# A change to a kernel

A Trainium2 kernel in raw Bass. Each change is traced through the code before it is run; then its result is given, and at the end why.

## The inputs

From the reference program:

~~~python
D_MODEL = 1024
BATCH = 1
SEQ = 256
DEPTH = 1
CONV_CH = D_MODEL // 2
CONV_K = 31
CONV_GROUPS = 8
POOL_CH = D_MODEL // 2
POOL_WINDOWS = (2, 4, 8, 16)
N_POOL_GROUPS = len(POOL_WINDOWS)
POOL_GROUP_CH = POOL_CH // N_POOL_GROUPS
POOL_GROUP_OUT = D_MODEL // N_POOL_GROUPS
N_BRANCH = 2
COL_A_VAL = CONV_CH
COL_A_GATE = 2 * CONV_CH
COL_POOL = 2 * CONV_CH + POOL_CH
COL_GATE_A = COL_POOL + D_MODEL
IN_COLS = COL_POOL + N_BRANCH * D_MODEL
D_FF = ((8 * D_MODEL // 3 + 127) // 128) * 128
FFN_K = 3
ALPHA = (2.0 * DEPTH) ** 0.25
BETA = (8.0 * DEPTH) ** -0.25
LN_EPS = 1e-5
N_MOD = 6
DEPTH_2 = 2
N_MIXERS = 3
GDN_DK = 128
GDN_DV = 128
GDN_HEADS = D_MODEL // GDN_DK
GDN_CONV = 4
GDN_CHUNK = 64
GDN_QK = GDN_HEADS * GDN_DK
GDN_V = GDN_HEADS * GDN_DV
GDN_IN = 2 * GDN_QK + 2 * GDN_V + 2 * GDN_HEADS
MOBA_DH = 128
MOBA_HEADS = D_MODEL // MOBA_DH
MOBA_BLOCK = 256
MOBA_TOPK = 3
MOBA_QBLOCK = 16
ROPE_THETA = 500000.0
ROPE_DIMS = MOBA_DH // 4
RET_DK = 256
def setup_inputs(seed=0):
    out = dict(first_inputs(seed))
    for name, value in second_inputs(seed + 1).items():
        if name != "x":
            out[name + "_2"] = value
    return out
def setup_inputs(seed=0):
    import zlib
    import numpy as np
    out = dict(_drawn_inputs(seed))
    spreads = {}
    factors = {'b_ada': 8.0,
     'b_dw_a': 8.0,
     'ln_a_g': 8.0,
     'ln_a_b': 49.013,
     'pool_scale': 8.0,
     'b_dw_f': 8.0,
     'a_norm_g_2': 22.712}
    for name, (base, spread) in spreads.items():
        noise = np.random.default_rng([zlib.crc32(name.encode()), seed]).standard_normal(out[name].shape)
        drawn = base * np.exp(spread * noise) if base else spread * noise
        out[name] = jnp.asarray(drawn.astype(out[name].dtype))
    for name, factor in factors.items():
        out[name] = (out[name] * factor).astype(out[name].dtype)
    return out
~~~

## The kernel

This version passes the check below. Parts that the changes do not touch are left out, as marked.

~~~python
from contextlib import ExitStack
import numpy as np
import concourse.bass as bass
from concourse import mybir
F = mybir.dt.float32
FR = mybir.dt.float32r
ALU = mybir.AluOpType
ACT = mybir.ActivationFunctionType
AX = mybir.AxisListType
P = 128
S = 256
D = 1024
NC = D // P
FF = 22
# ... lines 15 to 19 left out
RAW = 11
# ... lines 21 to 49 left out
ATT_BANK = {what: 4 + i % 4 for i, what in enumerate(ATT)}
ATT_OUT = {"tile": lambda n: ("qk_out", n), "s": lambda n: ("smax", (n, 1)), "t": lambda n: ("probT", n),
           "a": lambda n: ("att_lo", n)}
ATT_FREE = {what: ATT_OUT[ATT[i - 4][0]](ATT[i - 4][1]) for i, what in enumerate(ATT) if i > 3}
# ... lines 54 to 56 left out
def stream_plan():
# ... lines 58 to 81 left out
    for i, u in enumerate(w):
# ... lines 83 to 89 left out
PLAN = stream_plan()
UNITS = [u for u in PLAN if u[0] != "ada"]
UNIT = {u: j for j, u in enumerate(UNITS)}
PLACE = [i for i, u in enumerate(PLAN) if u[0] != "ada"]
# ... lines 94 to 107 left out
def delta_order(do):
# ... lines 109 to 170 left out
    tile(16, [step, then("state", 0)], [step])
    tile(17, [step, then("carry", 0)], [step, then("vturn", 1), then("vturn", 3)])
    tile(18, [step, then("solve", 2)], [step])
    tile(19, [then("qk", 0)], [then("solve", 1)])
    tile(20, [then("qsum", 0)], [then("state", 1), then("qk", 1)])
    tile(21, [then("o", 0)], [then("carry", 1), then("qsum", 1), then("gsq", 0)])
    tile(22, [then("o", 1), then("gsq", 1), then("gate", 0, 1)])
    tile(23, [then("qk", 2), then("solve", 3)], [then("gturn", 0), then("gturn", 1), then("qsum", 2)])
    do["last"]()
    do["gout"](0)
    do["qk"](3)
    do["o"](2)
    do["gout"](1)
    do["qsum"](3)
    do["gsq"](2)
    do["gate"](2)
    do["gout"](2)
    do["o"](3)
    do["gturn"](2)
    do["gsq"](3)
    do["gate"](3)
    do["gout"](3)
    do["gout"](4)
    do["gturn"](3)
    for k in range(5, 8):
        do["gout"](k)
SHARED = {"first_norm": ("xbn", "xmv", "xrs", "xstat", "xn_v", "xT_v"), "first_act": ("silu_c", "xsd", "xn_a", "xT_a"),
          "pool": ("win_sum", "win", "pool_edge", "pool_rest", "mean_pool", "pooled"),
          "softmax": ("smax", "sneg", "psum", "prob"), "rotary": ("rope", "roped"),
          "softplus": ("soft", "gg", "gcum", "nbeg", "sdec"),
          "rule_pe": ("kturn_mm", "kk", "turnT_mm", "P_mm", "T_mm", "TT_mm", "rv_mm", "vn_mm", "state_mm",
                      "carry_mm", "qss_mm", "qk", "o_mm", "gturn_mm"),
# ... lines 203 to 209 stand in the diff
class Marks:
    def __init__(self, make):
        self.make, self.sems, self.place, self.count, self.counting = make, {}, {}, {}, True
    def sem(self, name):
        name = SEM_OF.get(name, name)
        if name not in self.sems:
            self.sems[name] = self.make("s_" + name)
        return self.sems[name]
    def up(self, name, key=0):
        chain = SEM_OF.get(name, name)
        n = self.count[chain] = self.count.get(chain, 0) + 1
        if self.counting:
            assert (name, key) not in self.place, (name, key)
            self.place[name, key] = n
        assert self.place[name, key] == n, (name, key)
        return self.sem(name), 1
    def at(self, name, key=0):
        return self.sem(name), 1 if self.counting else self.place[name, key]
    def ready(self):
        self.count, self.counting = {}, False
class Waits:
    def __init__(self, g):
        self.g, self.passed = g, {}
    def wait_ge(self, sem, value):
        if self.passed.get(sem.name, 0) < value:
            self.passed[sem.name] = value
            self.g.wait_ge(sem, value)
class Counting:
    def wait_ge(self, sem, value):
        return self
    def then_inc(self, sem, value):
        return self
# ... lines 242 to 244 left out
    tensor_reduce = reciprocal = stream_shuffle = tensor_tensor_reduce = memset = dma_start = bn_stats = bn_aggr = matmul
def program(nc, wts, head, vecs, csts, rows, xtok, xT, low_dram, inv_dram, out):
    with ExitStack() as ctx:
# ... lines 248 to 274 left out
        sm = sb("sm", [P, 256])
# ... lines 276 to 278 left out
        bank = [ctx.enter_context(nc.psum_tensor(f"ps{i}", [P, 512], F)) for i in range(8)]
# ... lines 280 to 286 left out
        up, at = marks.up, marks.at
        raws = [sem(f"s_raw{i}") for i in range(RAW)]
        s_vec, s_cst, s_x, s_out, s_first = sem("s_vec"), sem("s_cst"), sem("s_x"), sem("s_out"), sem("s_first")
        s_rows_in = sem("s_rows_in")
# ... lines 291 to 313 left out
        def smv(o, n=2):
            return sm[:, o:o + 8 * n].rearrange("p (c n) -> p c n", c=n)
# ... lines 316 to 327 left out
        tm, tT, rv, vn = groups(B[0]), groups(B[1]), groups(h), groups(vb)
        og = tT
        lm = [Z[:, a:a + 1024].rearrange("p (c i s) -> p c i s", c=2, i=4) for a in (3072, 4096)]
        qsq = crow[:, :].rearrange("p (u i s) -> p u i s", u=2, i=2)
        kss, ks, qss, mo, ocf = (smv(o) for o in (176, 192, 208, 224, 240))
        blk_low, blk_inv = ev[:, 0, :], blk[:, 0, :]
        tm_blk = st[:, 0, :].rearrange("p (n j) -> p n j", n=16)
        blk_of = eps[:, 8:16]
        bm = [blk_low.rearrange("p (j i) -> p i j", j=16), blk_inv.rearrange("p (i j) -> p i j", i=16)]
        def blocks(v, lv, side):
            return v.rearrange("p i (b h m) -> p i b h m", h=2, m=1 << lv)[:, :, :, side, :]
        def two(t, u):
            q, i = u // 2, u % 2 * 2
            return t.rearrange("p (c q) i s -> p c q i s", c=2)[:, :, q, i:i + 2, :]
        def turned_out(nid, k):
            return bank[OUT_BANKS[nid][k // 2]][:, (k % 2) * S:(k % 2) * S + S]
        def tokens_by(v, c, q):
            return v[:, c, 4 * q:4 * q + 4].unsqueeze(2).to_broadcast([P, 4, P])
        def tile_bank(n):
            return 4 + n % 3 if n < 8 else n % 3
        def by_two(b):
            return bank[b][:, :].rearrange("p (c i s) -> p c i s", c=2, i=2)
        zt = B[5][:, :, :].rearrange("p a b -> p (a b)").rearrange("p (c n) -> p c n", c=2)
        ss = Z[:, 3072:4096].rearrange("p (g i s) -> p g i s", g=2, i=4)
        pm = ev[:, :, :].rearrange("p a b -> p (a b)").rearrange("p (g i s) -> p g i s", g=2, i=4)
        qq, kk_, sw = B[2], B[3], B[4]
        pr = B[0][:, :, :].rearrange("p a b -> p (a b)").rearrange("p (h s) -> p h s", h=8)
        p0 = B[1][:, 0:4, :].rearrange("p a b -> p (a b)").rearrange("p (h s) -> p h s", h=8)
        pT3 = B[4][:, :, :].rearrange("p a b -> p (a b)")[:, 0:1536].rearrange("p (h s) -> p h s", h=4)
        stat = smv(176, 8)
        vv = B[5][:, :, :].rearrange("p a b -> p (a b)").rearrange("p (c n) -> p c n", c=2)
        ofin = h[:, :, :].rearrange("p a b -> p (a b)").rearrange("p (c n) -> p c n", c=2)
# ... lines 360 to 365 stand in the diff
        xh = B[5]
        yt = B[2][:, :, :].rearrange("p a b -> p (a b)").rearrange("p (c n) -> p c n", c=2)
        xst, xmv, xrs, xnm = sm[:, 0:24].rearrange("p (c n) -> p c n", c=2), sm[:, 24:28], sm[:, 28:30], sm[:, 30:31]
        POOL_BANKS = (6, 6, 7, 7, 5, 5, 6, 6)
        X1_V, H2_V = (0, 1), (0, 1, 4, 5)
        PE_TAPS = list(range(15, 31))
        TAPS_AT = {n: t for n, t in zip(range(1, 13), (1, 1, 1, 2, 2, 1, 2, 2, 1, 1, 1, 1))}
        def sync(g, s):
            g.dma_start(first[:, :], head).then_inc(s_first, 16)
            for c in range(2):
                g.dma_start(xt[:, c, :], xtok[c]).then_inc(s_xtok[c], 16)
            for i in range(len(PLAN)):
                if i == 32:
                    g.dma_start(vec[:, :], vecs).then_inc(s_vec, 16)
                elif i == 36:
                    g.dma_start(cst[:, :], csts).then_inc(s_cst, 16)
                elif i == 40:
                    g.dma_start(xa[:, :, :], xT).then_inc(s_x, 16)
                if i >= RAW:
                    kind, n = PLAN[i - RAW]
                    if kind == "ada":
                        s.wait_ge(*at("ada", n))
                    else:
                        s.wait_ge(*at("lo", UNIT[kind, n]))
                g.dma_start(raw[:, i % RAW, :], wts[i]).then_inc(raws[i % RAW], 16)
                if PLAN[i] == ("w131", 8):
                    s.wait_ge(*at("scores", 7))
                    g.dma_start(B[2][:, :, :].rearrange("p a b -> p (a b)"), rows).then_inc(s_rows_in, 16)
                if PLAN[i][0] == "gdn" and PLAN[i][1] in DELTA_AT:
                    what, q = DELTA_AT[PLAN[i][1]]
                    if what == "low":
                        s.wait_ge(*at("low", (0, q)))
                        s.wait_ge(*at("low", (1, q)))
                        for b in range(4):
                            d = slice(16 * b, 16 * b + 16)
                            g.dma_start(low_dram[q, :, b].rearrange("n i j -> i n j"),
                                        lm[q][d, :, :, d].rearrange("p c i s -> p (c i) s")).then_inc(s_low[q], 16)
                    elif what == "blk":
                        s.wait_ge(s_low[0], 128)
                        s.wait_ge(s_low[1], 128)
                        g.dma_start(blk_low, low_dram.rearrange("q n b i j -> (q n b) (i j)")).then_inc(s_blk, 16)
                    elif what == "inv":
                        s.wait_ge(*at("inv", 15))
                        g.dma_start(inv_dram.rearrange("q n b i j -> (q n b) (i j)"), blk_inv).then_inc(s_inv, 16)
                    else:
                        s.wait_ge(s_inv, 16)
# ... lines 412 to 418 stand in the diff
        def gpsimd(g, s):
            g.memset(idle[:, :].bitcast(F), 1.0).then_inc(*up("fill", "idle"))
            g.memset(ones[:, 0, :], 1.0 / 1024).then_inc(*up("fill", "1024"))
            g.memset(ones[:, 1, :], 1.0 / 512).then_inc(*up("fill", "512"))
            g.memset(ones[:, 2, :], 1.0).then_inc(*up("fill", "one"))
            g.memset(eps[:, 0:1], LN_EPS).then_inc(*up("fill", "eps"))
            g.memset(eps[:, 2:3], LN_EPS / ALPHA2 ** 2).then_inc(*up("fill", "eps_a"))
# ... lines 426 to 431 stand in the diff
                for _ in range(n):
                    g.matmul(bank[b][:, 0:S], idle[:, 0:P], idle[:, :], start=True, stop=True, skip_group_check=True)
            def three(o, wh, wl, xh, xl, first, last, flip=False):
                for n, (a, b) in enumerate(((wh, xh), (wh, xl), (wl, xh))):
                    l, r = (b, a) if flip else (a, b)
                    m = g.matmul(o, l, r, start=first and n == 0, stop=last and n == 2, skip_group_check=True)
                return m
            def tile(kind, n, b, h_of, free=None):
                j = UNIT[kind, n]
                wh, wl = slot(j)
                if free:
                    s.wait_ge(*free)
                s.wait_ge(*at("lo", j))
                for k in range(8):
                    if h_of in BY_TOKENS:
                        s.wait_ge(*at("hl", (h_of, part_of(k), 0)))
                        s.wait_ge(*at("hl", (h_of, part_of(k), 1)))
                    else:
                        s.wait_ge(*at("hl", (h_of, k)))
                    m = three(bank[b][:, 0:S], wh[:, k * P:k * P + P], wl[:, k * P:k * P + P], hh[:, k, :], hl[:, k, :],
                              k == 0, k == 7)
                m.then_inc(*up("unit", j))
            def first_tiles(units, banks, h_of, frees=()):
                for f in frees:
                    s.wait_ge(*f)
                for k in range(8):
                    s.wait_ge(*at("hl", (h_of, k)))
                    for (kind, n), b in zip(units, banks):
                        j = UNIT[kind, n]
                        wh, wl = slot(j)
                        s.wait_ge(*at("lo", j))
                        m = three(bank[b][:, 0:S], wh[:, k * P:k * P + P], wl[:, k * P:k * P + P], hh[:, k, :],
                                  hl[:, k, :], k == 0, k == 7)
                        if k == 7:
                            m.then_inc(*up("unit", j))
            def rows_in(kind, k, b0, xh, xl, made, first, last, frees=()):
                j = UNIT[kind, k]
                wh, wl = slot(j)
# ... lines 470 to 473 left out
                for n in range(8):
                    m = three(acc(b0, n), wh[:, n * P:n * P + P], wl[:, n * P:n * P + P], xh, xl, first and n % 2 == 0,
                              last)
                    if last and n in (1, 3, 5):
                        m.then_inc(*up("acc", (kind, n // 2)))
                m.then_inc(*up("unit", j))
# ... lines 480 to 520 left out
            for n in range(8):
                if n == 2:
                    j = UNIT["pool", 0]
                    wh, wl = slot(j)
                    s.wait_ge(*at("lo", j))
                    for i in range(8):
                        s.wait_ge(*(at("gate_a", (1, 3, 7)[i // 2]) if i < 6 else at("yb", 1)))
                        s.wait_ge(*at("pooled", i // 2))
                        m = three(acc(POOL_BANKS[i], i % 2), wh[:, i * P:i * P + P], wl[:, i * P:i * P + P], fh[:, i // 2, :],
                                  fl[:, i // 2, :], i % 2 == 0, True)
                        if i % 2:
                            m.then_inc(*(up("unit", j) if i == 7 else up("yb_mm", i)))
# ... lines 533 to 559 left out
                    s.wait_ge(*made(k))
                    for c in range(2):
                        m = g.transpose(bank[TOK_BANKS[nid][2 * c + k // 4]][:, (k % 4) * P:(k % 4) * P + P],
                                        xa[:, k, c * P:c * P + P], ident)
                    if k in (3, 7):
                        m.then_inc(*up("tok_in", (nid, k // 4)))
            def turn_out(nid):
                for half in range(2):
                    for c in range(2):
                        s.wait_ge(*at("norm_a" if half else "norm_v", (nid, c)))
                        for k in range(4 * half, 4 * half + 4):
                            m = g.transpose(turned_out(nid, k)[:, c * P:c * P + P], nt[:, c, k * P:k * P + P], ident)
                    m.then_inc(*up("turned", (nid, half)))
            turn_in("x1", lambda k: at("res", ("x1", k)))
            spin(14, 6)
            turn_out("x1")
            turn_in("h2", lambda k: at("n_v" if k in X1_V else "n_a", ("x1", k)))
            spin(12, 6)
            turn_out("h2")
            R3 = [4, 5, 6, 7]
            def carry_in(y, k, cs=(0, 1)):
                for c in cs:
                    if y in BY_TOKENS:
                        s.wait_ge(*at("n_v" if k < 4 else "n_a", (y, k, c)))
                    else:
                        s.wait_ge(*at("n_v" if k in H2_V else "n_a", (y, k)))
                    g.matmul(bank[2 * c + k // 4][:, (k % 4) * P:(k % 4) * P + P], xa[:, k, c * P:c * P + P], ident,
                             is_transpose=True, start=k % 4 == 0, stop=False, skip_group_check=True)
            def rows_out_of(kind, k, xh, xl, made, cs, last, between=None):
                j = UNIT[kind, k]
                wh, wl = slot(j)
                s.wait_ge(*at("lo", j))
# ... lines 592 to 602 stand in the diff
                    m.then_inc(*up("unit", j))
            def turn_tok(nid, c, frees, halves=(0, 1)):
                for half in halves:
                    s.wait_ge(*at("norm_a" if half else "norm_v", (nid, c)))
                    s.wait_ge(*frees[half])
                    for i in range(4):
                        k = 4 * half + i
                        m = g.transpose(bank[4 + 2 * c + half][:, i * P:i * P + P], nt[:, c, k * P:k * P + P], ident)
                    m.then_inc(*up("turned", (nid, c, half)))
            def tokens_unit(kind, nid, k, c):
                j = UNIT[kind, k]
                wh, wl = slot(j)
                v = slice(c * P, c * P + P)
                s.wait_ge(*at("lo", j))
                s.wait_ge(*at("hl", (nid, part_of(k), c)))
                for n in range(2):
                    m = three(bank[2 * c + n][:, :], wh[:, n * 512:n * 512 + 512], wl[:, n * 512:n * 512 + 512],
                              hh[:, k, v], hl[:, k, v], k == 0, k == 7, flip=True)
                if c:
                    m.then_inc(*up("unit", j))
                elif (kind, k) == ("vt", 7):
                    m.then_inc(*up("tok", kind))
            def absorb(kind, nid, frees):
                turn_tok(nid, 0, frees[0], (1,))
                for k in range(4):
                    tokens_unit(kind, nid, k, 0)
                    if k == 2:
                        turn_tok(nid, 1, frees[1])
                for k in range(4):
                    tokens_unit(kind, nid, k, 1)
            def ffn_tokens(kup, kdown, kr, nid, frees, between=None):
                def down(j, cs):
# ... lines 635 to 694 left out
            def z(k):
                j = UNIT["gz", k]
                wh, wl = slot(j)
# ... lines 698 to 700 left out
                for b in (2, 0, 1, 3):
                    c, n = b // 2, b % 2
                    m = three(bank[b][:, :], wh[:, n * 512:n * 512 + 512], wl[:, n * 512:n * 512 + 512],
# ... lines 704 to 706 left out
                m.then_inc(*up("unit", j))
# ... lines 708 to 728 left out
            def gdn_tile(n, half):
# ... lines 730 to 734 left out
                wh, wl = slot(j)
                s.wait_ge(*(at("z", n % 3) if n in (8, 9, 10) else at("conv4", n - 3)))
                s.wait_ge(*at("lo", j))
                for k in range(4 * half, 4 * half + 4):
                    m = three(bank[tile_bank(n)][:, 0:S], wh[:, k * P:k * P + P], wl[:, k * P:k * P + P], hh[:, k, :],
                              hl[:, k, :], k == 0, k == 7)
                if half:
                    m.then_inc(*up("unit", j))
# ... lines 743 to 850 left out
            delta_order({"z": z, "ba": ba, "soft": nothing, "gsum": gsum, "rows": rows, "decays": nothing, "tile": gdn_tile,
                         "kturn": kturn, "kk": kk, "inv": nothing, "fill": nothing, "turnT": turnT, "level_p": level_p,
                         "level_t": level_t, "vturn": vturn, "solve": solve, "state": state, "carry": carry,
                         "last": residual_in, "qk": qk, "o": o, "gsq": nothing, "gate": nothing, "gturn": gturn, "gout": gout,
# ... lines 855 to 937 left out
            ffn_tokens("w131", "w21", "w13r1", "x5", x5_free)
        def scalar(g, s):
            def high(j):
                if j < len(UNITS):
                    s.wait_ge(*landed(PLACE[j]))
                    if j >= SPLIT:
                        s.wait_ge(*at("unit", j - SPLIT))
# ... lines 945 to 993 left out
            for t in range(4):
                s.wait_ge(*(at("acc", ("ina", t)) if t < 3 else at("unit", UNIT["ina", 7])))
# ... lines 996 to 1001 left out
            for n in range(8):
                if n < 4:
                    s.wait_ge(*(at("acc", ("inb", 2)) if n < 2 else at("unit", UNIT["inb", 7])))
# ... lines 1005 to 1009 left out
                s.wait_ge(*at("unit", UNIT["in", 12 + n]))
                g.activation(ga[:, n, :], bank[[2, 3, 4, 5][n % 4]][:, 0:S], ACT.Sigmoid).then_inc(*up("gate_a", n))
            for n in range(8):
                if n == 2:
                    for i in range(8):
                        s.wait_ge(*(at("unit", UNIT["pool", 0]) if i > 5 else at("yb_mm", i + 1 - i % 2)))
# ... lines 1016 to 1022 left out
                s.wait_ge(*at("unit", UNIT["in", 20 + n]))
# ... lines 1024 to 1032 left out
            for c in range(2):
                s.wait_ge(*at("tmv", ("ya", c)))
                g.activation(frs[:, c, :], fmv[:, c, 1:2], ACT.Sqrt, bias=eps[:, 0:1]).then_inc(*up("tsd", ("ya", c)))
            table(ACT.Silu)
            s.wait_ge(*at("tnm", ("ya", 1)))
            g.activation(yt[:, 1, 0:512], bank[1][:, :], ACT.Identity, scale=frs[:, 1, :],
                         bias=fnm[:, 1, :]).then_inc(*up("norm_a", ("ya", 1)))
            s.wait_ge(*at("turned", ("ya", 1)))
            for k in range(4):
                g.activation(cv[:, k, :], acc(6, k), ACT.Silu, scale=V("ln_a_g", k), bias=V("ln_a_b", k)).then_inc(*up("silu_y", k))
                s.wait_ge(*at("unit", UNIT["in", 27]))
# ... lines 1044 to 1057 left out
            def normed(nid):
                for c in range(2):
                    s.wait_ge(*at("tmv", (nid, c)))
                g.activation(frs, fmv[:, :, 1:2], ACT.Sqrt, bias=eps[:, 0:1]).then_inc(*up("tsd", nid))
                s.wait_ge(*at("tnm", nid))
                for c in range(2):
                    g.activation(nt[:, c, 512:1024], bank[TOK_BANKS[nid][2 * c + 1]][:, :], ACT.Identity, scale=frs[:, c, :],
                                 bias=fnm[:, c, :]).then_inc(*up("norm_a", (nid, c)))
# ... lines 1066 to 1088 left out
            def ffn(kup, kdown, conv):
                for j in range(FF):
                    for half in (0, 1):
# ... lines 1092 to 1094 left out
                        s.wait_ge(*at("unit", UNIT[kup, n]))
# ... lines 1096 to 1108 left out
                    if j >= 4:
                        s.wait_ge(*at("unit", UNIT[kdown, j - 4]))
# ... lines 1111 to 1116 left out
            def norm_tokens(nid, gain, bias, j):
                def deviation(c):
                    s.wait_ge(*at("tmv", (nid, c)))
                    g.activation(frs[:, c, :], fmv[:, c, 1:2], ACT.Sqrt, bias=eps[:, 2:3]).then_inc(*up("tsd", (nid, c)))
                def normed(c):
                    s.wait_ge(*at("tnm", (nid, c)))
                    g.activation(nt[:, c, 512:1024], bank[2 * c + 1][:, :], ACT.Identity, scale=frs[:, c, :],
                                 bias=fnm[:, c, :]).then_inc(*up("norm_a", (nid, c)))
# ... lines 1125 to 1150 left out
            def ffn_tokens(kup, kdown, kr):
                for k in range(8):
                    high(UNIT[kr, k] + AHEAD)
                s.wait_ge(*at("unit", UNIT[kr, 7]))
                for c in range(2):
                    g.activation(half_ev[:, c, :], bank[2 * c][:, :], ACT.Silu).then_inc(*up("f4_gate", (kup, c)))
                for j in range(4, FF):
                    for half in (0, 1):
# ... lines 1159 to 1164 left out
                        s.wait_ge(*at("unit", UNIT[kup, n]))
# ... lines 1166 to 1173 left out
                    s.wait_ge(*at("unit", UNIT[kdown, j - 4]))
# ... lines 1175 to 1187 left out
            def zsilu():
                for b in (2, 0, 1, 3):
                    s.wait_ge(*(at("z_mm", b) if b != 3 else at("unit", UNIT["gz", 7])))
                    g.activation(zt[:, b // 2, b % 2 * 512:b % 2 * 512 + 512], bank[b][:, :],
                                 ACT.Silu).then_inc(*up("z", b))
            def soft(i):
                if i == 0:
# ... lines 1195 to 1197 left out
                    g.activation(sm[:, 80:88], V("a_log", 0, 8), ACT.Exp).then_inc(*up("softe", 1))
# ... lines 1199 to 1228 left out
            def gdn_tile(n, half):
# ... lines 1230 to 1235 left out
                s.wait_ge(*at("unit", UNIT["gdn", t]))
# ... lines 1237 to 1317 left out
            def gturn(u):
# ... lines 1319 to 1321 left out
                if u == 2:
                    s.wait_ge(*at("unit", UNIT["gdn", DELTA_TILES[-1]]))
# ... lines 1324 to 1330 left out
            delta_order({"z": nothing, "ba": nothing, "soft": soft, "gsum": nothing, "rows": rows, "decays": decays,
                         "tile": gdn_tile, "kturn": kturn, "kk": kk, "inv": nothing, "fill": fill, "turnT": turnT,
                         "level_p": level_p, "level_t": level_t, "vturn": vturn, "solve": one_bank, "state": state,
                         "carry": one_bank, "last": lambda: silu(23), "qk": qk, "o": o, "gsq": gsq, "gate": gate,
# ... lines 1335 to 1358 left out
            def apply(hd):
                b = ATT_BANK["a", hd]
                s.wait_ge(*at("applied", hd))
                if hd == 0:
                    s.wait_ge(*at("unit", UNIT["vt", 7]))
                g.activation(hh[:, hd, :], bank[b][:, 0:S], ACT.Copy).then_inc(*up("att_hi", hd))
            for n in range(16):
                high(UNIT["qkv", n] + AHEAD)
                s.wait_ge(*at("unit", UNIT["qkv", n]))
# ... lines 1368 to 1383 left out
            s.wait_ge(*at("tok", "vt"))
# ... lines 1385 to 1400 left out
            ffn_tokens("w131", "w21", "w13r1")
            table(ACT.Sqrt)
            for c in range(2):
                s.wait_ge(*at("fmv", c))
                g.activation(frs[:, c, :], fmv[:, c, 1:2], ACT.Sqrt, bias=eps[:, 2:3]).then_inc(*up("fsd", c))
                s.wait_ge(*at("fnm", c))
                g.activation(ofin[:, c, 512:1024], bank[2 * c + 1][:, :], ACT.Identity, scale=frs[:, c, :],
                             bias=fnm[:, c, :]).then_inc(*up("fa", c))
        def vector(g, s):
            def ada(i):
# ... lines 1411 to 1416 left out
                g.tensor_tensor_reduce(r, r, crow[:, :], 1.0, 0.0, ALU.mult, ALU.add,
                                       mod[:, col:col + 1]).then_inc(*up("ada", n))
                if n < 16 or n % 8 == 7:
# ... lines 1420 to 1422 left out
                    g.scalar_tensor_tensor(out=m, in0=m, scalar=1.0 if name[:2] == "sc" else 0.0,
                                           in1=b_ada[:, a:col + 1], op0=ALU.add, op1=ALU.add).then_inc(*up("mod", key))
# ... lines 1425 to 1432 left out
            def residual_gated(nid, b0, kind, gate, name, n_xs):
                s.wait_ge(*at("mod", name))
                for n in range(8):
                    s.wait_ge(*at("xs", (n_xs, n)))
                    s.wait_ge(*(at("unit", UNIT[kind]) if n > 5 else at("acc", (kind[0], n // 2))))
                    g.scalar_tensor_tensor(out=xa[:, n, :], in0=acc(b0, n), scalar=gate(n), in1=xs[:, n, :], op0=ALU.mult,
                                           op1=ALU.add).then_inc(*up("res", (nid, n)))
            for c in range(2):
                s.wait_ge(*xtok_in[c])
                for i in range(2):
                    g.bn_stats(xst[:, c, 6 * i:6 * i + 6], xt[:, c, 512 * i:512 * i + 512]).then_inc(*up("xbn", (c, i)))
                s.wait_ge(*at("xbn", (c, 1)))
                g.bn_aggr(xmv[:, 2 * c:2 * c + 2], xst[:, c, :].rearrange("p (i n) -> p i n", i=2)).then_inc(*up("xmv", c))
# ... lines 1446 to 1481 left out
            def tap(i):
                for t in range(4):
                    w, src = V("w_dw_a", t * 31 + i), ypad[:, t, 2 + i:2 + i + S]
                    if i == 0:
                        s.wait_ge(*at("ya", t))
                        g.tensor_scalar(cv[:, t, :], src, w, V("b_dw_a", t), ALU.mult, ALU.add).then_inc(*up("tap", (i, t)))
                    else:
                        s.wait_ge(*at("tap", (i - 1, t)))
                        g.scalar_tensor_tensor(out=cv[:, t, :], in0=src, scalar=w, in1=cv[:, t, :], op0=ALU.mult,
                                               op1=ALU.add).then_inc(*up("tap", (i, t)))
            def window(lev):
# ... lines 1493 to 1498 left out
                g.tensor_tensor(dst[:, lev:4, sh:272], src[:, lev:4, sh:272], src[:, lev:4, 0:272 - sh],
                                ALU.add).then_inc(*up("win_sum", lev))
# ... lines 1501 to 1543 left out
            for c in range(2):
                s.wait_ge(*at("ya_tok", c))
                g.bn_stats(fst[:, c, 0:6], bank[c][:, :]).then_inc(*up("tbn", ("ya", c)))
                s.wait_ge(*at("tbn", ("ya", c)))
                g.bn_aggr(fmv[:, c, :], fst[:, c, 0:6].rearrange("p (i n) -> p i n", i=1)).then_inc(*up("tmv", ("ya", c)))
            for c in range(2):
                s.wait_ge(*at("tsd", ("ya", c)))
                g.reciprocal(frs[:, c, :], frs[:, c, :]).then_inc(*up("trs", ("ya", c)))
                s.wait_ge(*at("trs", ("ya", c)))
                if c == 0:
                    g.tensor_scalar(yt[:, 0, 0:512], bank[0][:, :], fmv[:, 0, 0:1], frs[:, 0, :], ALU.subtract,
                                    ALU.mult).then_inc(*up("norm_v", ("ya", 0)))
                else:
                    g.scalar_tensor_tensor(out=fnm[:, 1, :], in0=fmv[:, 1, 0:1], scalar=-1.0, in1=frs[:, 1, :], op0=ALU.mult,
# ... lines 1558 to 1571 left out
            for n in range(8):
                s.wait_ge(*(at("unit", UNIT["pw", 3]) if n > 5 else at("acc", ("pw", n // 2))))
# ... lines 1574 to 1576 left out
                g.tensor_tensor(mg[:, n, :], mg[:, n, :], yb[:, n, :], ALU.add).then_inc(*up("merged", n))
# ... lines 1578 to 1584 left out
            def normed(nid):
                for n in range(2):
                    for c in range(2):
                        s.wait_ge(*at("tok_in", (nid, n)))
                        g.bn_stats(fst[:, c, 6 * n:6 * n + 6], bank[TOK_BANKS[nid][2 * c + n]][:, :]).then_inc(*up("tbn", (nid, c, n)))
                for c in range(2):
                    s.wait_ge(*at("tbn", (nid, c, 1)))
                    g.bn_aggr(fmv[:, c, :], fst[:, c, :].rearrange("p (i n) -> p i n", i=2)).then_inc(*up("tmv", (nid, c)))
                s.wait_ge(*at("tsd", nid))
                g.reciprocal(frs, frs).then_inc(*up("trs", nid))
                s.wait_ge(*at("trs", nid))
                g.scalar_tensor_tensor(out=fnm, in0=fmv[:, :, 0:1], scalar=-1.0, in1=frs, op0=ALU.mult,
                                       op1=ALU.mult).then_inc(*up("tnm", nid))
                for c in range(2):
                    g.tensor_scalar(nt[:, c, 0:512], bank[TOK_BANKS[nid][2 * c]][:, :], fmv[:, c, 0:1], frs[:, c, :], ALU.subtract,
                                    ALU.mult).then_inc(*up("norm_v", (nid, c)))
            def turned_affine(nid, k, gain, bias, o):
                s.wait_ge(*at("turned", (nid, k // 4)))
                g.tensor_scalar(o[:, k, :], turned_out(nid, k), gain(k), bias(k), ALU.mult, ALU.add).then_inc(*up("n_v", (nid, k)))
# ... lines 1604 to 1625 left out
            def ffn(kup, kdown, conv):
                for j in range(FF):
                    for half in (0, 1):
# ... lines 1629 to 1631 left out
                        if conv:
                            s.wait_ge(*at("tap2", t))
                            g.scalar_tensor_tensor(out=e[:, 1:], in0=p[:, 0:S - 1], scalar=V("w_dw_f", n * 3 + 1),
                                                   in1=e[:, 1:], op0=ALU.mult, op1=ALU.add).then_inc(*up("tap1", t))
                            s.wait_ge(*at("tap1", t))
                            g.scalar_tensor_tensor(out=e[:, 2:], in0=p[:, 0:S - 2], scalar=V("w_dw_f", n * 3),
                                                   in1=e[:, 2:], op0=ALU.mult, op1=ALU.add).then_inc(*up("ff_conv", (kup, t)))
# ... lines 1639 to 1650 left out
            def norm_tokens(nid, kind, gain, bias, j):
                def stats(c):
                    s.wait_ge(*(at("unit", UNIT[kind]) if c else at("tok", kind[0])))
                    for n in range(2):
                        g.bn_stats(fst[:, c, 6 * n:6 * n + 6], bank[2 * c + n][:, :]).then_inc(*up("tbn", (nid, c, n)))
                    s.wait_ge(*at("tbn", (nid, c, 1)))
                    g.bn_aggr(fmv[:, c, :], fst[:, c, :].rearrange("p (i n) -> p i n", i=2)).then_inc(*up("tmv", (nid, c)))
                def normed(c):
                    s.wait_ge(*at("tsd", (nid, c)))
                    g.reciprocal(frs[:, c, :], frs[:, c, :]).then_inc(*up("trs", (nid, c)))
                    s.wait_ge(*at("trs", (nid, c)))
                    g.scalar_tensor_tensor(out=fnm[:, c, :], in0=fmv[:, c, 0:1], scalar=-1.0, in1=frs[:, c, :], op0=ALU.mult,
                                           op1=ALU.mult).then_inc(*up("tnm", (nid, c)))
                    g.tensor_scalar(nt[:, c, 0:512], bank[2 * c][:, :], fmv[:, c, 0:1], frs[:, c, :], ALU.subtract,
                                    ALU.mult).then_inc(*up("norm_v", (nid, c)))
                def affine(c, k):
                    s.wait_ge(*at("turned", (nid, c, 0)))
                    g.tensor_scalar(xa[:, k, c * P:c * P + P], bank[4 + 2 * c][:, k * P:k * P + P], gain(k), bias(k), ALU.mult,
                                    ALU.add).then_inc(*up("n_v", (nid, k, c)))
# ... lines 1670 to 1699 left out
            def ffn_tokens(kup, kdown, kr):
                for k in range(8):
                    low(UNIT[kr, k] + AHEAD)
                for c in range(2):
                    s.wait_ge(*at("f4_gate", (kup, c)))
                    s.wait_ge(*at("unit", UNIT[kr, 7]))
# ... lines 1706 to 1735 left out
            def soft(i):
                if i == 0:
                    g.tensor_reduce(blk_of, ident.rearrange("p (b j) -> p b j", b=8), AX.X, ALU.add).then_inc(*up("block_of"))
                    s.wait_ge(*at("beta"))
                    g.tensor_tensor(ax, pba[:, :, 8:16], V("dt", 0, 8).unsqueeze(1).to_broadcast([P, 2, 8]),
                                    ALU.add).then_inc(*up("soft", 0))
# ... lines 1742 to 1744 left out
                    g.scalar_tensor_tensor(out=ex, in0=rl, scalar=-2.0, in1=ax, op0=ALU.mult,
                                           op1=ALU.add).then_inc(*up("soft", 2))
                else:
                    s.wait_ge(*at("softe", 2))
                    g.tensor_tensor(ex, ex, rl, ALU.add).then_inc(*up("soft", 3))
                    s.wait_ge(*at("soft", 3))
                    g.scalar_tensor_tensor(out=gg, in0=ex, scalar=-1.0,
                                           in1=sm[:, 80:88].unsqueeze(1).to_broadcast([P, 2, 8]), op0=ALU.mult,
# ... lines 1753 to 1789 left out
            def last():
                convolve(23)
                low(UNIT["gdn", DELTA_TILES[23]] + AHEAD)
            def convolve(n):
# ... lines 1794 to 1796 left out
                for i in (2, 1, 0):
                    d = 3 - i
                    m = g.scalar_tensor_tensor(out=dst[:, d:], in0=bank[b][:, 0:S - d], scalar=V("a_conv", t * 4 + i),
                                               in1=dst[:, d:], op0=ALU.mult, op1=ALU.add)
# ... lines 1801 to 1803 left out
            def kturn(q):
                take_bank()
                take_bank()
                for c in range(2):
                    s.wait_ge(*at("ksq", (c, q)))
                    g.tensor_reduce(kss[:, c, 4 * q:4 * q + 4], rv[:, 2 * c + q], AX.X, ALU.add).then_inc(*up("kss", (c, q)))
                if q:
                    s.wait_ge(*at("kss", (1, 1)))
                    g.tensor_scalar(ks, kss, NORM_EPS, None, ALU.add).then_inc(*up("ks", 0))
# ... lines 1813 to 1876 left out
            def carry(q):
# ... lines 1878 to 1881 left out
                for i in range(4):
                    hd = 4 * q + i
                    m = g.scalar_tensor_tensor(out=rv[:, 2 + q, i, :], in0=bank[b][:, i * P:i * P + P],
                                               scalar=nbeg[:, 1, hd:hd + 1], in1=rv[:, 2 + q, i, :], op0=ALU.mult,
                                               op1=ALU.add)
# ... lines 1887 to 1895 left out
            def qsum(u):
                b, hs = take_bank() if u == 3 else 3, slice(2 * u, 2 * u + 2)
                s.wait_ge(*at("qss_mm", u))
                g.tensor_scalar(qss[:, :, hs], bank[b][:, 0:4].rearrange("p (c n) -> p c n", c=2), P * NORM_EPS,
                                P * NORM_EPS * NORM_EPS, ALU.mult, ALU.add).then_inc(*up("qss", u))
# ... lines 1901 to 1903 left out
            def gsq(u):
                hs = slice(2 * u, 2 * u + 2)
                s.wait_ge(*at("osq", u))
                g.tensor_reduce(mo[:, :, hs], two(tm, u), AX.X, ALU.add).then_inc(*up("oss", u))
                s.wait_ge(*at("oss", u))
                s.wait_ge(*at("qss", u))
                g.scalar_tensor_tensor(out=mo[:, :, hs], in0=mo[:, :, hs], scalar=1.0 / P, in1=qss[:, :, hs], op0=ALU.mult,
                                       op1=ALU.add).then_inc(*up("orms", u))
# ... lines 1912 to 1936 left out
            delta_order({"z": nothing, "ba": nothing, "soft": soft, "gsum": nothing, "rows": rows, "decays": nothing,
                         "tile": gdn_tile, "kturn": kturn, "kk": kk, "inv": inv, "fill": nothing, "turnT": turnT,
                         "level_p": level_p, "level_t": level_t, "vturn": one_bank, "solve": solve, "state": one_bank,
                         "carry": carry, "last": last, "qk": qk, "o": o, "gsq": gsq, "gate": gate, "gturn": gturn, "gout": gout,
# ... lines 1941 to 1946 left out
            def rope(dst, n):
# ... lines 1948 to 1955 left out
                g.tensor_tensor(x, x, y, ALU.add).then_inc(*up("roped", i))
            def scores(hd):
                b, x = ATT_BANK["s", hd], stat[:, hd, :]
                s.wait_ge(*at("scores", hd))
                g.tensor_tensor_reduce(p0[:, hd, :], bank[b][:, 0:P], C("caus"), 1.0, -3e38, ALU.add, ALU.max,
                                       x[:, 0:1]).then_inc(*up("smax", (hd, 0)))
                g.tensor_tensor_reduce(pr[:, hd, :], bank[b][:, P:3 * P], C("caus0", 0, 256), 1.0, -3e38, ALU.add,
# ... lines 1963 to 1981 left out
                if n in (2, 4, 6, 8):
                    rope(qq, n - 2)
                if n == 10:
                    rope(kk_, 0)
                if n in (12, 14):
                    scores(n - 12)
                    scores(n - 11)
            rope(kk_, 6)
            low(UNIT["vt", 4] + AHEAD)
            scores(4)
            scores(5)
            weights(0)
            weights(1)
            low(UNIT["vt", 5] + AHEAD)
            scores(6)
            scores(7)
            weights(2)
            weights(3)
            low(UNIT["vt", 6] + AHEAD)
            for hd in (4, 5, 6, 7):
                weights(hd)
            s.wait_ge(*at("unit", UNIT["vt", 7]))
            for b in (2, 3):
                g.tensor_scalar(vv[:, 1, (b - 2) * 512:(b - 2) * 512 + 512], bank[b][:, :], 1.0 / ALPHA2, None,
                                ALU.mult).then_inc(*up("v_v", b))
            low(UNIT["vt", 7] + AHEAD)
            apply(0)
            apply(1)
            for k in range(6):
                low(UNIT["bout", k] + AHEAD)
                apply(k + 2)
            norm_tokens("x5", ("bout", 7), veccol("ln1_g_2", 1), veccol("ln1_b_2", 1), UNIT["w13r1", 2])
# ... lines 2014 to 2024 stand in the diff
                                       op0=ALU.subtract, op1=ALU.mult).then_inc(*up("fcent", c))
                s.wait_ge(*at("fsd", c))
                g.reciprocal(frs[:, c, :], frs[:, c, :]).then_inc(*up("frs", c))
                s.wait_ge(*at("frs", c))
                g.scalar_tensor_tensor(out=fnm[:, c, :], in0=fmv[:, c, 0:1], scalar=-1.0, in1=frs[:, c, :], op0=ALU.mult,
# ... lines 2030 to 2040 stand in the diff
        block = ctx.enter_context(nc.Block())
        @block.sync
        def _(g):
            sync(g, Waits(g))
        @block.gpsimd
        def _(g):
            gpsimd(g, Waits(g))
        @block.scalar
        def _(g):
            scalar(g, Waits(g))
        @block.tensor
        def _(g):
            tensor(g, Waits(g))
        @block.vector
        def _(g):
            vector(g, Waits(g))
ADA = [1, 0, 2, 4, 3, 5]
def _constants():
    i = np.arange(P)
    tri = (i[:, None] <= i[None, :]).astype(np.float32)
    caus = np.where(i[None, :] <= i[:, None], 0.0, NEG).astype(np.float32)
    lev = []
    for n in range(4, 7):
        m = 1 << n
        same = (i[:, None] // (2 * m)) == (i[None, :] // (2 * m))
        lev.append((same & ((i[:, None] // m) % 2 == 1) & ((i[None, :] // m) % 2 == 0)).astype(np.float32))
    freq = np.power(np.float32(500000.0), -np.arange(16, dtype=np.float32) / np.float32(16)).astype(np.float32)
    ang = np.arange(S, dtype=np.float32)[None, :] * freq[:, None]
    cos = np.zeros((P, S), np.float32)
    sin = np.zeros((P, S), np.float32)
    cos[0:16] = cos[16:32] = np.cos(ang)
    sin[0:16] = -np.sin(ang)
    sin[16:32] = np.sin(ang)
    cnt = np.concatenate([1.0 / np.minimum(np.arange(16) + 1, w) for w in (2, 4, 8, 16)]).astype(np.float32)
    parts = {"tri": tri, "caus0": np.zeros_like(caus), "caus": caus, "tcaus": np.ascontiguousarray(caus.T),
             "lev": np.concatenate(lev, axis=1), "eye16": np.broadcast_to(np.eye(16, dtype=np.float32).reshape(1, 256), (P, 256)), "cos": cos, "sin": sin,
             "icnt": np.broadcast_to(cnt, (P, 64))}
    return np.ascontiguousarray(np.concatenate([parts[n] for n, _ in CST], axis=1))
def _cols(a):
    return np.asarray(a).reshape(-1, P).T
def _vectors(x):
    taps = lambda w: np.asarray(w).reshape(w.shape[0], -1, P).transpose(2, 1, 0).reshape(P, -1)
    w_in = np.asarray(x["a_w_in_2"])[0]
    parts = {
# ... lines 2085 to 2094 left out
    return np.ascontiguousarray(np.concatenate([parts[n] for n, _ in VEC], axis=1))
# ... lines 2096 to 2100 left out
def _weights(x):
# ... lines 2102 to 2104 left out
    units = {
# ... lines 2106 to 2115 left out
        "w131": _nmaj(g["f_w13_2"][1]), "w21": g["f_w2_2"][1].reshape(FF, P, 1024),
# ... lines 2117 to 2120 left out
def kernel(**inputs):
# ... lines 2122 to 2135 left out
    aps = {k: nc.dram_tensor(k, a.shape, F, kind="ExternalInput").ap() for k, a in arrays.items()}
    out = nc.dram_tensor("out", (1, S, D), F, kind="ExternalOutput").ap()
    between = [nc.dram_tensor(f"between{i}", (2, 8, 8, 16, 16), F, kind="Internal").ap() for i in range(2)]
# ... lines 2139 to 2141 left out
~~~

## The check

Each version is built for the chip and then run in the instruction-level simulator with its race detector on. The run must end, and the outputs must be finite and agree with the reference within bounds. A version can fail by a data race, a semaphore race, a deadlock, NaN or inf, wrong values, a read of memory that it has not written, or a refusal by the build. The simulator fills memory that was never written with NaN and refuses most reads of bytes that still belong to an earlier tile.

## Change 1, to the kernel above

~~~diff
--- before.py
+++ after.py
@@ -203,7 +203,7 @@
           "rule_act": ("ksq", "kd", "klen", "turnT", "rv", "state", "qsq", "osq", "osd", "gh"),
           "rule_dve": ("kss", "ks", "low", "inv", "T", "TT", "P", "wd", "vn", "r1", "qss", "qdec", "attn", "oss", "orms", "ocf",
                        "gated", "gl"), "merge": ("gated_a", "merged", "merged_lo"),
-          "last_norm": ("fbn", "fmv", "fcent", "frs", "fnm", "fgain", "out_tok"), "last_act": ("fsd", "fa"),
+          "last_norm": ("fbn", "fmv", "fcent", "frs", "fnm", "fgain", "out_tok"), "last_pool": ("pgain", "out_pool"), "last_act": ("fsd", "fa"),
           "tok_norm": ("tbn", "tmv", "trs", "tnm", "norm_v"), "tok_act": ("tsd", "norm_a"), "f4_act": ("f4_gate", "f4_hi"),
           "f4_dve": ("f4", "f4_lo")}
 SEM_OF = {e: name for name, events in SHARED.items() for e in events}
@@ -360,6 +360,7 @@
         nt = B[0][:, :, :].rearrange("p a b -> p (a b)").rearrange("p (c n) -> p c n", c=2)
         half_ev = ev[:, :, :].rearrange("p a b -> p (a b)").rearrange("p (c n) -> p c n", c=2)
         row_gb = B[2][:, :, :].rearrange("p a b -> p (a b)").rearrange("p (r n) -> p r n", r=2)
+        lst = sm[:, 32:80].rearrange("p (c n) -> p c n", c=2)
         fst, fmv, frs, fnm = (sm[:, a:b].rearrange("p (c n) -> p c n", c=2) for a, b in ((0, 24), (24, 28), (28, 30), (30, 32)))
         mg, xs, ga, yb = B[1], B[2], B[4], B[5]
         xt = B[4][:, :, :].rearrange("p a b -> p (a b)").rearrange("p (c n) -> p c n", c=2)
@@ -412,7 +413,7 @@
                         g.dma_start(tm_blk, inv_dram.rearrange("q n b i j -> (b i) (q n) j")).then_inc(s_tm, 16)
             for c in range(2):
                 for n in range(2):
-                    s.wait_ge(*at("out_tok", (c, n)))
+                    s.wait_ge(*(at("out_tok", (c, n)) if c or not n else at("out_pool")))
                     v = slice(512 * n, 512 * n + 512)
                     g.dma_start(out[c, :, v], ofin[:, c, v]).then_inc(s_out, 16)
             s.wait_ge(s_out, 64)
@@ -426,6 +427,12 @@
             g.memset(eps[:, 1:2], NORM_EPS).then_inc(*up("fill", "eps2"))
             g.memset(ypad[:, :, 0:32], 0.0).then_inc(*up("fill", "pad"))
             g.memset(up_pad[:, :, 0:16], 0.0).then_inc(*up("fill", "pool"))
+            v = ofin[:, 0, 512:1024]
+            s.wait_ge(s_rows_in, 16)
+            s.wait_ge(*at("fa", 0))
+            g.tensor_tensor(v, v, row_gb[:, 0, 512:1024], ALU.mult).then_inc(*up("pgain"))
+            s.wait_ge(*at("pgain"))
+            g.tensor_tensor(v, v, row_gb[:, 1, 512:1024], ALU.add).then_inc(*up("out_pool"))
         def tensor(g, s):
             def spin(n, b=7):
                 s.wait_ge(*at("fill", "pad"))
@@ -592,11 +599,14 @@
                 s.wait_ge(*made)
                 for c in cs:
                     v = slice(c * P, c * P + P)
-                    for n in range(2):
-                        m = three(bank[2 * c + n][:, :], wh[:, n * 512:n * 512 + 512], wl[:, n * 512:n * 512 + 512],
+                    parts = ((0, 512), (512, 512)) if not last or kind != "w21" else ((0, 512), (512, 256), (768, 256))
+                    for n, (a, w) in enumerate(parts):
+                        m = three(bank[2 * c + a // 512][:, a % 512:a % 512 + w], wh[:, a:a + w], wl[:, a:a + w],
                                   xh[:, v], xl[:, v], False, last, flip=True)
                         if between and n == 0:
                             between()
+                        if last and kind == "w21" and n < 2:
+                            m.then_inc(*up("last_mm", (c, n)))
                     if last:
                         m.then_inc(*(up("unit", j) if c else up("tok", kind)))
                 if 1 in cs and not last:
@@ -2014,11 +2024,14 @@
             ffn_tokens("w131", "w21", "w13r1")
             s.wait_ge(s_rows_in, 16)
             for c in range(2):
-                s.wait_ge(*(at("unit", UNIT["w21", FF - 1]) if c else at("tok", "w21")))
+                s.wait_ge(*at("last_mm", (c, 0)))
                 for n in range(2):
-                    g.bn_stats(fst[:, c, 6 * n:6 * n + 6], bank[2 * c + n][:, :]).then_inc(*up("fbn", (c, n)))
-                s.wait_ge(*at("fbn", (c, 1)))
-                g.bn_aggr(fmv[:, c, :], fst[:, c, :].rearrange("p (i n) -> p i n", i=2)).then_inc(*up("fmv", c))
+                    g.bn_stats(lst[:, c, 6 * n:6 * n + 6], bank[2 * c][:, n * S:n * S + S]).then_inc(*up("fbn", (c, n)))
+                for n in range(2, 4):
+                    s.wait_ge(*(at("last_mm", (c, 1)) if n < 3 else at("unit", UNIT["w21", FF - 1]) if c else at("tok", "w21")))
+                    g.bn_stats(lst[:, c, 6 * n:6 * n + 6], bank[2 * c + 1][:, n % 2 * S:n % 2 * S + S]).then_inc(*up("fbn", (c, n)))
+                s.wait_ge(*at("fbn", (c, 3)))
+                g.bn_aggr(fmv[:, c, :], lst[:, c, :].rearrange("p (i n) -> p i n", i=4)).then_inc(*up("fmv", c))
                 s.wait_ge(*at("fmv", c))
                 v = ofin[:, c, 0:512]
                 g.scalar_tensor_tensor(out=v, in0=bank[2 * c][:, :], scalar=fmv[:, c, 0:1], in1=row_gb[:, 0, 0:512],
@@ -2030,11 +2043,11 @@
                                        op1=ALU.mult).then_inc(*up("fnm", c))
                 g.scalar_tensor_tensor(out=v, in0=v, scalar=frs[:, c, :], in1=row_gb[:, 1, 0:512], op0=ALU.mult,
                                        op1=ALU.add).then_inc(*up("out_tok", (c, 0)))
-                v = ofin[:, c, 512:1024]
-                s.wait_ge(*at("fa", c))
-                g.tensor_tensor(v, v, row_gb[:, 0, 512:1024], ALU.mult).then_inc(*up("fgain", c))
-                s.wait_ge(*at("fgain", c))
-                g.tensor_tensor(v, v, row_gb[:, 1, 512:1024], ALU.add).then_inc(*up("out_tok", (c, 1)))
+            v = ofin[:, 1, 512:1024]
+            s.wait_ge(*at("fa", 1))
+            g.tensor_tensor(v, v, row_gb[:, 0, 512:1024], ALU.mult).then_inc(*up("fgain", 1))
+            s.wait_ge(*at("fgain", 1))
+            g.tensor_tensor(v, v, row_gb[:, 1, 512:1024], ALU.add).then_inc(*up("out_tok", (1, 1)))
         for engine in (sync, gpsimd, scalar, tensor, vector):
             engine(Counting(), Counting())
         marks.ready()
~~~

### Trace

Step 1. The hunks, in order.
- `SHARED`: a new chain `last_pool` holds `pgain` and `out_pool`. `last_mm` is in no chain, so it gets a semaphore of its own.
- `lst = sm[:, 32:80]`: two rows of 24 columns for four bn_stats records per token half.
- sync: the store of (c 0, n 1) waits on `out_pool` in place of `out_tok`.
- gpsimd: waits for `s_rows_in` and `fa` 0, then a multiply and an add on `ofin[:, 0, 512:1024]`.
- tensor, `rows_out_of`: the last `w21` unit is cut into widths 512, 256, 256, and `last_mm` (c, 0) and (c, 1) are raised.
- vector statistics: four bn_stats of 256 columns go into `lst`, with a staged wait.
- vector tail: gain and bias on the upper half stay for c = 1 only.

Step 2. The chain `last_pool`. GpSimd raises `pgain` to 1 and `out_pool` to 2. Its own `s.wait_ge(*at("pgain"))` stands between the dependent operations, and sync waits for 2. Only GpSimd increments it. Both names use key 0 by default in `up` and `at`, so the lookup agrees. The tuple `(at("out_tok", (c, n)) if c or not n else at("out_pool"))` picks `out_pool` for c=0, n=1 only; `out_tok` (0,1) is no longer raised and no longer looked up. This closes.

Step 3. `lst`. Width 80 - 32 = 48, so 24 per c, which is four records of six. Slices for n = 0..3 are 0:6, 6:12, 12:18, 18:24, all written before `bn_aggr`, which waits for `fbn` (c, 3). Do bytes 32:80 hold anything live? `fst`, `fmv`, `frs`, `fnm` end at 32. `sm[:, 80:88]` begins where `lst` ends, and `stat` is at 176. The names that may lie in 32:80 are in omitted lines; the printed uses that could be theirs (soft, carry) belong to the delta phase, finished before the qkv phase. Nothing printed reads them here.

Step 4. Aggregation. Four records of 256 elements replace two of 512; the counts are equal, so mean and variance over 1024 columns are the same. `fmv` keeps its place at 24:28.

Step 5. GpSimd operands. `ofin` is a view of `h` and `row_gb` of `B[2]`, both SBUF, so the rule against PSUM on that engine is not touched. ACT writes `ofin[:, 0, 512:1024]` with `fa` 0. The chain `last_act` counts fsd 0, fa 0, fsd 1, fa 1 as 1..4, so the wait is for 2. `row_gb` is landed by the rows DMA, waited at 16. DVE meanwhile writes `ofin[:, c, 0:512]` and `ofin[:, 1, 512:1024]`, disjoint bytes. Could GpSimd and DVE lock each other out? A port lock costs time only, and neither waits for the other's semaphore while holding it.

Step 6. The vector tail. The removed wait on `fa` for c = 0 now stands in gpsimd. For c = 1, `s.wait_ge(*at("fa", 1))` remains. ACT needs `fnm` c = 1 before `fa` 1, and DVE raises it inside the loop before the tail. No cycle. `fgain` has key 1 only, and is waited with key 1.

Step 7. `rows_out_of` for the last `w21` unit. The parts are:
- n=0: a=0, w=512, bank 2c, columns 0:512.
- n=1: a=512, w=256, bank 2c+1, columns 0:256.
- n=2: a=768, w=256, bank 2c+1, columns 256:512.

`three` returns its third matmul. Part 0 carries `last_mm` (c, 0), part 1 `last_mm` (c, 1), part 2 `tok` or `unit`. One increment each, values 1, 2, 3, 4 for c = 0 then 1. If `between` runs after n = 0, `m` still names part 0's matmul. Other calls keep the two old parts. With start False, the narrower matmuls add onto the columns where earlier ones set the bits. Values are right. The callers lie partly in omitted lines, so whether `between` is given for the last unit cannot be seen.

Step 8. Vector reads against these writes, c = 0.
- DVE passes `last_mm` >= 1 and reads bank 0 columns 0:256 and 256:512. PE is now on bank 1. TensorE matmuls complete in program order, so every write to bank 0 has ended. Clean.
- n = 2: DVE waits for `last_mm` (0, 1), value 2, then reads `bank[1][:, 0:256]`.
- PE, straight after raising that 2, issues three matmuls to bank 1 columns 256:512, with 128 output rows, hence all four quadrants.

Is there an order between this read and those writes? The event after them is `tok` `w21`, and DVE waits on it only at n = 3. PE waits on nothing from DVE between part 1 and part 2. So the read of bank 1 and the write to bank 1 have no order. The bytes are disjoint, 0:1024 against 1024:2048, but the PSUM page of the Trainium skill says that two engines on one bank and quadrant collide even at disjoint columns, that the hardware does not arbitrate, and that guarding must be by bank.

Step 9. Does time close it? PE needs about 6 matmuls of 256 columns after part 0, at 256/2.4 + 2.5, about 109 ns each, so roughly 650 ns. DVE first does two bn_stats of 256 on PSUM, by the cycle table (120 + 256)/0.96, about 390 ns each, 780 ns. On a usual run the third read may come after part 2. That is speed, not an ordering edge, and a detector working from semaphores does not take it as one.

Step 10. c = 1. The same shape on bank 3: DVE waits for `last_mm` 4, reads columns 0:256, while part 2 writes 256:512 and `unit` is awaited only at n = 3. Again no edge exists. The printed code elsewhere signals by whole banks: `rows_in` marks `acc` at n in (1, 3, 5), the pool unit at odd i, and z per bank. The old statistics waited for the whole half.

Step 11. ACT's `fa` c reads bank 2c+1 after `fnm`, which DVE raises after its four bn_stats. DVE's later `fcent` reads bank 2c. ACT and DVE stay on different banks.

Step 12. Weighing. Semaphores, bytes, values and progress hold on the printed lines. The fault left is the unordered bank sharing of step 8, first at bank 1 and again at bank 3. The remaining doubt is whether the detector works by bank or by bytes, and by order or by time. The expectation is a report of a PSUM bank conflict between the bn_stats of n = 2 and the last 256-column matmuls.

Verdict before the run: it fails with a data race (chance of passing: 27 in 100).

### Result

The version failed with a data race.

~~~text
PsumBankConflict: PSUM bank conflict (core 0): DVE READ(ps1) and the earlier PE WRITE(ps1) both use PSUM bank 1, partitions 0-31, and nothing orders them: the earlier instruction is PE instruction #7219 and engine DVE is only synchronized with PE instructions through #7216.
Prior Instruction I-10941 :  PE Matmult out=[dt.float32@ps1_set+256:[[512, 128], [1, 256]]] in=[dt.float32r@lo_set+768:[[5120, 128], [1, 256]], dt.float32r@fh_set+256:[[1024, 128], [1, 128]]] start_tensor_calc=False stop_tensor_calc=True tile_size=(128, 128) tile_position=(0, 0)  update:S[s_tok]++1
Current Instruction I-13400 : DVE BNStats wait:S[s_last_mm]>=2 out=[dt.float32@sm_set+44:[[256, 128], [1, 6]]] in=[dt.float32@ps1_set:[[512, 128], [1, 256]]]  update:S[s_last_norm]++1
~~~

## Trying a fix

Step 8 found this: DVE's bn_stats at n = 2 reads `ps1` after only `s_last_mm` >= 2 (PE #7216), while PE #7219, which raises `s_tok`, writes `ps1` from column 256. The wait must cover the whole bank; step 10's bank 3 needs the same.

~~~diff
--- before.py
+++ after.py
@@ -2029,5 +2029,5 @@
                     g.bn_stats(lst[:, c, 6 * n:6 * n + 6], bank[2 * c][:, n * S:n * S + S]).then_inc(*up("fbn", (c, n)))
                 for n in range(2, 4):
-                    s.wait_ge(*(at("last_mm", (c, 1)) if n < 3 else at("unit", UNIT["w21", FF - 1]) if c else at("tok", "w21")))
+                    s.wait_ge(*(at("unit", UNIT["w21", FF - 1]) if c else at("tok", "w21")))
                     g.bn_stats(lst[:, c, 6 * n:6 * n + 6], bank[2 * c + 1][:, n % 2 * S:n % 2 * S + S]).then_inc(*up("fbn", (c, n)))
                 s.wait_ge(*at("fbn", (c, 3)))
~~~

Both reads of bank 2c+1 now wait for the last matmul into it, `tok` for c = 0 and `unit` for c = 1. The early reads of banks 0 and 2 still start at `last_mm` (c, 0), when PE has left them. No count moves, `last_mm` (c, 1) merely loses its reader, and PE waits on nothing new. The remaining risk is an older use of `sm[:, 32:80]` in left-out lines or a hidden fault in the GpSimd tail; both look unlikely. Chance of passing: 91 in 100.

The patched version passed the check.

The run confirms the wait on each half's last matmul before either read of bank 2c + 1; the bank 3 case was not tested alone, and the patched version was not run on a chip. This cures the fault: the added order is what a shared bank needs. It gives up overlapping the third `bn_stats` with the last 256-column matmuls, which leaves the 256-column split of the matmuls without a purpose and `last_mm` (c, 1) without a wait of its own. The early reads of banks 0 and 2 and the GpSimd tail stay.

## Why change 1 failed

The deciding rule is the check's own, PSUM bank and partitions with nothing ordering the two engines. The Trainium skill's PSUM page agrees: a TensorE write and a VectorE read in one bank and quadrant collide even at disjoint columns. Before the change, the statistics of each half waited for `tok` or `unit`, raised after its last matmul.

On a chip an overlap raises `PSUM_COLLISION` and the reader mostly gets wrong data. Whether the two overlap on a given run depends on timing, not run.

The trace in hindsight. The forecast of a failure was right, and step 8 decided it. Its "guarding must be by bank" is stricter than the page, which asks for a guard by bank and quadrant; these matmuls write all four quadrants, so the finding stands. Step 7's order of increments is borne out by the wait at 2. Step 11 is false in "DVE's later `fcent`" if later than `fnm` is meant: `fcent` is issued before `fnm`; the banks stay different all the same. Step 9 recounts correctly (about 655 ns against 783 ns) and rightly refuses to count time as an order. Step 12's doubt is settled: the check works by bank and by ordering. Step 3 rests on left-out lines for columns 32:80; the patched version still uses them and passed, so the check found no conflict there. Step 10's conflict at bank 3 is not named by the message, and the patched version orders that read too.

To carry over. When a change signals part of a PSUM bank early so another engine can read it, check whether TensorE still writes the rest of that bank in the same quadrants; disjoint columns do not separate them, an ordered wait or another bank or quadrant does.
